# Two adaptively modulated layers: Mamba with FFN, differential attention with routed experts

A Trainium2 kernel in Tile, and a series of changes to it. Each change is traced through the code, then its result is given.

The kernel runs 256 tokens of width 1024 through a Mamba block, a gated FFN, differential attention and a mixture of eight experts, each joined to the residual `xr` through a gate. Weights stream through rings of raw fp32 tiles and are cut into F32R high and low parts, so that three matmuls stand for one fp32 product. The modulation vectors are built beside the main work: `ada_part` accumulates weight rows times `scol` in `acc`, `ada_cols` sums over partitions and adds the bias into `mcol`, and `ada_rows` spreads the gate columns over all partitions of `gate`. `slot`, `push` and `fin_piece` set the code order of these pieces, and Tile orders their accesses with semaphores. The expert part walks a list of weight items, with eight fixed PSUM banks `pb`, some of them lent out by `room` for gathers, transposes and the combination of expert outputs.

## The inputs

The reference program's inputs, by name, type and shape:

~~~text
x: float32 [1, 256, 1024]
c: float32 [1, 1024]
ada_w0: float32 [1024, 6144]
ada_b0: float32 [6144]
m_w_in: float32 [1024, 6176]
m_conv_w: float32 [4, 4096]
m_conv_b: float32 [4096]
m_dt_bias: float32 [32]
m_a_log: float32 [32]
m_d_skip: float32 [32]
m_norm_g: float32 [2048]
m_w_out: float32 [2048, 1024]
ffn_w_gate: float32 [1024, 2816]
ffn_w_up: float32 [1024, 2816]
ffn_w_down: float32 [2816, 1024]
ada_w1: float32 [1024, 6144]
ada_b1: float32 [6144]
a_w_qkv: float32 [1024, 3072]
a_lam_q1: float32 [64]
a_lam_k1: float32 [64]
a_lam_q2: float32 [64]
a_lam_k2: float32 [64]
a_subln_g: float32 [128]
a_w_o: float32 [1024, 1024]
moe_w_router: float32 [1024, 8]
moe_w_gate: float32 [8, 1024, 3584]
moe_w_up: float32 [8, 1024, 3584]
moe_w_down: float32 [8, 3584, 1024]
final_g: float32 [1024]
~~~

## The kernel

This version passes the check below. Parts that the changes do not touch are left out, as marked.

~~~python
import math
from contextlib import ExitStack
import concourse.bass as bass
import concourse.tile as tile
from concourse import mybir
from concourse._compat import with_exitstack
F32 = mybir.dt.float32
F32R = mybir.dt.float32r
BF = mybir.dt.bfloat16
I32 = mybir.dt.int32
AF = mybir.ActivationFunctionType
OP = mybir.AluOpType
AX = mybir.AxisListType
ET = mybir.EngineType
P = 128
T = 256
D = 1024
KD = D // P
NE = 8
NFC = 7
NF = 11
NEG = -1e30
EPS = 1e-6
@with_exitstack
def kernel_body(ctx: ExitStack, tc: tile.TileContext, a, out, stop=None, dbg=None):
    nc = tc.nc
    x_in, c_in = a["x"], a["c"]
    const = ctx.enter_context(tc.tile_pool(name="const", bufs=1))
    psum = ctx.enter_context(tc.tile_pool(name="psum", bufs=1, space=bass.MemoryType.PSUM))
    ringp = ctx.enter_context(tc.tile_pool(name="ring", bufs=1))
    wstack, mstack = ctx.enter_context(ExitStack()), ExitStack()
    gp = wstack.enter_context(tc.tile_pool(name="gates", bufs=1))
    wpool = dict(pool=wstack.enter_context(tc.tile_pool(name="wp", bufs=1)), size=1024, bufs=6, cut=False)
    mb = mstack.enter_context(tc.tile_pool(name="mamba", bufs=1))
    ctx.enter_context(tc.manual_schedule())
    groups = {}
    def banks(**g):
        groups.clear()
        groups.update({k: [list(v), 0] for k, v in g.items()})
    def bank(tag, shape=None, dt=F32):
        g = groups[tag]
        n = g[0][g[1] % len(g[0])]
        g[1] += 1
        t = psum.tile([P, 512 if dt == F32 else 1024], dt, name=f"ps{tag}", tag=f"bank{n}", bufs=1)
        if shape is None:
            return t
        n = math.prod(shape)
        if len(shape) == 1:
            return t[:, :n]
        names = "abcd"[:len(shape)]
        return t[:, :n].rearrange("p (" + " ".join(names) + ") -> p " + " ".join(names),
                                  **dict(zip(names, shape)))
    def emit(*chains):
        chains = [list(c) for c in chains if c]
        while chains:
            for c in chains:
                c.pop(0)()
            chains = [c for c in chains if c]
# ... lines 59 to 62 left out
    RAW = 6
    more = [None, 0, 0]
    spare = {}
    def unit(parts, *loads):
        return {"loads": loads, "parts": parts, "raw": None}
    def part(kind, u, x):
        if not any(u is v for v in units[-16:]):
            units.append(u)
        mic.append((kind, u, x))
    def gran(u, view):
        part("g", u, view)
    def ada(l, j, n):
        if n % 2 == 0:
            src = rows(a[f"ada_w{l}"], 2 * n * P, 4)[:, :, j * 512:(j + 1) * 512]
            ada_units[l, j, n // 2] = unit(2, *[((lambda r, i=i: kf(r, 4)[:, i:i + 2]), src[:, i:i + 2]) for i in (0, 2)])
        part("a", ada_units[l, j, n // 2], (l, j, n))
    ada_units = {}
    def fetch():
        while st["dma"] < len(units):
# ... lines 82 to 87 left out
            elif more[1] and more[2] % (RAW + more[1]) < more[1]:
                u["raw"] = more[0].tile([P, 2048], F32, name="raw", tag="more", bufs=more[1])
            else:
                u["raw"] = ringp.tile([P, 2048], F32, name="raw", tag="raw", bufs=RAW)
# ... lines 92 to 100 left out
    def part_done(u):
        u["parts"] -= 1
        if u["parts"] == 0:
            st["done"] += 1
        fetch()
    def split(src, n, cols=None):
# ... lines 107 to 111 left out
        wh = wpool["pool"].tile([P, size], F32R, name="wh", tag="wh", bufs=nb)
        wl = wpool["pool"].tile([P, size], F32R, name="wl", tag="wl", bufs=nb)
# ... lines 114 to 151 left out
    def flush(n=None):
        while pend and (n is None or pend[0][0] <= n):
            for f in pend.pop(0)[1]:
                f()
    def advance(limit=None, most=99):
        flush()
        return [c for _, _, c in parts(limit, most)]
    def push(*stages):
        pipe.append([s if isinstance(s, list) else [s] for s in stages])
    def slot(drip=5):
        fin_piece()
        flush()
        chains = []
        for kind, n, c in parts():
            if kind == "g":
                c[0]()
                pend.append((n, c[1:]))
            else:
                chains.append(c)
        now = []
        for p in pipe:
            c = p[0]
            if len(c) > drip:
                now.append(c[:drip])
                p[0] = c[drip:]
            else:
                now.append(p.pop(0))
        pipe[:] = [p for p in pipe if p]
        emit(*now, *chains)
    def drain():
        while pipe:
            emit(*[p.pop(0) for p in pipe])
            pipe[:] = [p for p in pipe if p]
# ... lines 185 to 193 left out
    def free(n=1):
        st["freed"] += n
    def rows(ap, r0, n):
        return ap[r0:r0 + n * P, :].rearrange("(k p) f -> p k f", p=P)
    def kf(r, k):
        return r.rearrange("p (k f) -> p k f", k=k)
# ... lines 200 to 213 left out
    jp = const.tile([P, P], I32, name="jp")
    nc.gpsimd.iota(jp, pattern=[[1, P]], base=0, channel_multiplier=-1)
    prm = mb.tile([49, P], F32, name="prm")
    ctmp = mb.tile([8, P], F32, name="ctmp")
    nc.sync.dma_start(ctmp, c_in.rearrange("b (k p) -> (b k) p", p=P))
    xr = const.tile([P, 2, D], F32, name="xr")
# ... lines 220 to 266 left out
    aparts = [(1, j, n) for j in range(len(ada_ffn) - 2, 12) for n in range(4)]
    def v_unit(c0, more=()):
        kgrans((w_qkv, c0, 512), more=more)
    v_unit(2048)
# ... lines 271 to 289 left out
    adab = mb.tile([96, P], F32, name="adab")
    for l in range(2):
        nc.scalar.dma_start(adab[48 * l:48 * l + 48, :], a[f"ada_b{l}"].rearrange("(k p) -> k p", p=P))
    prow = mb.tile([1, 96], F32, name="prow")
    for i, n in enumerate(("m_dt_bias", "m_a_log", "m_d_skip")):
        nc.scalar.dma_start(prow[:, i * 32:(i + 1) * 32], a[n][None, :])
    wr = const.tile([P, KD, NE], F32, name="wr")
    nc.scalar.dma_start(wr, rows(a["moe_w_router"], 0, KD))
    low = const.tile([P, NE, NE], F32, name="low")
    nc.gpsimd.iota(low, pattern=[[-1, NE], [1, NE]], base=0, channel_multiplier=0,
                   allow_small_or_imprecise_dtypes=True)
    ident = const.tile([P, P], F32, name="ident")
    nc.vector.tensor_scalar(ident, jp, 0.0, None, op0=OP.is_equal)
    ones = const.tile([P, P], F32, name="ones")
    nc.vector.memset(ones, 1.0)
    pcol = const.tile([P, 49], F32, name="pcol")
    scol = const.tile([P, KD], F32, name="scol")
    ps = bank("T")
    nc.tensor.transpose(ps[:, :8], ctmp, ident[:8, :8])
    nc.scalar.activation(scol, ps[:, :8], AF.Silu)
    mcol = const.tile([P, 2, 6, KD], F32, name="mcol")
    bcol = const.tile([P, 2, 6, KD], F32, name="bcol")
    gate = {(l, w): (gp if w == 2 else const).tile([P, D], F32, name=f"gate{l}{w}", tag=f"gate{w}", bufs=1)
            for l in range(2) for w in (2, 5)}
    accs_ = {}
    DV = {"ks": range(6)}
    def ada_part(u, l, j, n):
        rv = kf(u["raw"], 4)
        if n == 0:
            accs_[l, j] = ringp.tile([P, 512], F32, name="acc", tag="acc", bufs=2)
        acc = accs_[l, j]
        ks = [k for k in (2 * n, 2 * n + 1) if k in DV["ks"]]
        def f(k):
            if k == 0:
                nc.vector.tensor_scalar(acc, rv[:, 0, :], scol[:, 0:1], None, op0=OP.mult)
            else:
                nc.vector.scalar_tensor_tensor(acc, rv[:, k % 4, :], scol[:, k:k + 1], acc, op0=OP.mult, op1=OP.add)
        if n == 3 and len(DV["ks"]) == KD:
            fins.append((st["slot"] + 1, l, j))
        return [(lambda k=k: f(k)) for k in ks]
    acol = {}
    def ada_mm(l, j, ks):
# ... lines 332 to 336 left out
        for k in ks:
            for b in range(4):
                nc.tensor.matmul(acol[l, j][:, b:b + 1], rv[:, k - 4, b * P:(b + 1) * P], scol[:, k:k + 1],
                                 start=new and k == ks[0] and b == 0, stop=False, skip_group_check=True)
        if KD - 1 in ks:
            u["parts"] = 1
            part_done(u)
    def ada_cols(l, j):
        acc = accs_.pop((l, j))
        part = acol.pop((l, j), None)
        ps = bank("T") if part is None else part
        for b in range(4):
            nc.tensor.matmul(ps[:, b:b + 1], acc[:, b * P:(b + 1) * P], ones[:, 0:1], start=part is None, stop=True,
                             skip_group_check=part is not None)
        w, h = divmod(j, 2)
        dst = mcol[:, l, w, h * 4:h * 4 + 4]
        bias = bcol[:, l, w, h * 4:h * 4 + 4]
        if w in (1, 4):
            return [lambda: nc.vector.scalar_tensor_tensor(dst, ps[:, 0:4], 1.0, bias, op0=OP.add, op1=OP.add)]
        return [lambda: nc.vector.tensor_add(dst, ps[:, 0:4], bias)]
    def ada_rows(l, j):
        w, h = divmod(j, 2)
        ps = bank("T", [4, P])
        for b in range(4):
            nc.tensor.transpose(ps[:, b, :], mcol[:, l, w, 4 * h + b:4 * h + b + 1].to_broadcast([P, P]), ident)
        dst = gate[l, w][:, h * 512:(h + 1) * 512]
        return [lambda: nc.scalar.activation(dst, ps.rearrange("p b q -> p (b q)"), AF.Copy)]
    later = []
    def fin_piece():
        st["slot"] += 1
        if later and later[0][0] < st["slot"]:
            push(ada_rows(*later.pop(0)[1:]))
        elif fins and fins[0][0] < st["slot"]:
            l, j = fins.pop(0)[1:]
            if j // 2 in (2, 5):
                later.append((st["slot"] + 2, l, j))
            push([], ada_cols(l, j))
    def mm_ws(ps, w, hH, hL, ks=range(KD)):
        wh, wl = w
        for k in ks:
            nc.tensor.matmul(ps, wh[:, k, :], hH[:, k, :], start=k == 0, stop=False)
            nc.tensor.matmul(ps, wh[:, k, :], hL[:, k, :], start=False, stop=False)
            nc.tensor.matmul(ps, wl[:, k, :], hH[:, k, :], start=False, stop=k == KD - 1)
    def mm_ts(accs, w, y, first, last, tts=(0, 1)):
        wh, wl = w
        yh, yl = y
        for t in tts:
            s = slice(t * P, (t + 1) * P)
            for half in range(2):
                c = slice(half * 512, (half + 1) * 512)
                nc.tensor.matmul(accs[t][half], yh[:, s], wh[:, 0, c], start=first, stop=False)
                nc.tensor.matmul(accs[t][half], yh[:, s], wl[:, 0, c], start=False, stop=False)
            for half in range(2):
                c = slice(half * 512, (half + 1) * 512)
                nc.tensor.matmul(accs[t][half], yl[:, s], wh[:, 0, c], start=False, stop=last)
# ... lines 392 to 421 left out
    class Halves:
        def __init__(self, name):
            self.halves = [const.tile([P, 4, T], F32R, name=f"{name}{i}", tag=f"{name}{i}", bufs=1) for i in range(2)]
        def __getitem__(self, at):
            p, k, c = at
            if isinstance(k, slice):
# ... lines 428 to 437 left out
    stats = [const.tile([P, 8], F32, name=f"st{t}") for t in range(2)]
    def square_chain(t, junk, half):
        s = slice(half * 512, (half + 1) * 512)
        return lambda: nc.scalar.activation(junk[:, s], xr[:, t, s], AF.Square, accum_out=stats[t][:, half:half + 1])
# ... lines 442 to 458 left out
    def turn_x(t, xn, tag, q):
        ps = bank(tag, [4, P])
        for k in range(4):
            x, c = (xn[q], k * P) if isinstance(xn, list) else (xn, (4 * q + k) * P)
            nc.tensor.transpose(ps[:, k, :], x[:, c:c + P], ident)
        return ps
# ... lines 465 to 471 left out
    def boundary(accs, ys, g, scr, l, w):
        ws = [take() for _ in ys]
        n = len(ys)
        def mm(i, t):
            mm_ts(accs, ws[i], ys[i], False, i == n - 1, (t,))
        xn = [z[:, :D] for z in scr]
        junk = [z[:, D:] for z in scr]
        def h(t, q, dve):
            return h_chain(l, w, t, pt[q], kf(junk[t], KD), q, dve)
        emit(*advance(limit=wpool["bufs"], most=wpool["bufs"] - n))
        for i in range(n):
            mm(i, 0)
        emit(residual_chain(0, accs, g, xn[0], junk[0]))
        for i in range(n):
            mm(i, 1)
            free()
        if l is None:
            return w(residual_chain(1, accs, g, xn[1], junk[1]))
        c = advance(most=2)
        emit(*[x[:1] for x in c])
        emit(rms_chain(0, xn[0]))
        emit(*[x[1:] for x in c[:1]])
        pt = [turn_x(0, xn[0], "T", q) for q in range(2)]
        q0 = h(0, 0, ())
        emit(q0[:-1])
        emit(residual_chain(1, accs, g, xn[1], junk[1]))
        emit(q0[-1:])
        emit(*[x[1:] for x in c[1:]])
        emit(h(0, 1, ()))
        emit(*advance(most=1))
        emit(rms_chain(1, xn[1]))
        first(0)
        pt = [turn_x(1, xn[1], "T", q) for q in range(2)]
        emit(h(1, 0, (1, 3)), h(1, 1, (1, 3)))
        first(1)
        emit(*advance())
    def finish():
        for t in range(2):
            nc.sync.dma_start(out[0, t * P:(t + 1) * P, :], xr[:, t, :])
    with mstack:
        y3 = mb.tile([P, 16, T], F32, name="y3")
        scr = [y3.rearrange("p k q -> p (k q)")[:, t * 2 * D:(t + 1) * 2 * D] for t in range(2)]
        tri = mb.tile([P, P], F32, name="tri")
        nc.vector.tensor_scalar(tri, jp, 0.0, None, op0=OP.is_ge)
        identR = mb.tile([32, 32], F32R, name="identR")
        nc.vector.tensor_copy(identR, ident[:32, :32])
        negmask = mb.tile([P, 4, P], BF, name="negmask")
        for i in range(4):
            nc.vector.tensor_scalar(negmask[:, i, :], jp, 0.0, NEG, op0=OP.is_lt, op1=OP.mult)
        identb = mb.tile([P, P], BF, name="identb")
        nc.vector.tensor_scalar(identb, jp, 0.0, None, op0=OP.is_equal)
        cwr = mb.tile([P, P], F32, name="cwr", tag="xdd", bufs=2)
        nc.scalar.dma_start(cwr, a["m_conv_w"].rearrange("j (k p) -> (j k) p", p=P))
        wdt = mb.tile([P, KD, 32], F32, name="wdt", tag="E", bufs=4)
        nc.scalar.dma_start(wdt, rows(w_in, 0, KD)[:, :, 6144:6176])
        wdtH = mb.tile([P, KD, 32], F32R, name="wdtH", tag="E", bufs=4)
        wdtL = mb.tile([P, KD, 32], F32R, name="wdtL", tag="E", bufs=4)
        taps = mb.tile([P, 4, 32], F32, name="taps")
        bc = mb.tile([P, 96], F32, name="bc")
        dcol = mb.tile([P, 16], F32, name="dcol")
# ... lines 532 to 544 left out
        def norm_0(q, dve):
            return [h_chain(0, 0, t, pts[t][q], kf(scr[t][:, D:], KD), q, dve) for t in range(2)]
# ... lines 547 to 595 left out
        dt = mb.tile([P, 2, 32], F32, name="dt")
        dta = mb.tile([P, 2, 32], F32, name="dta")
        nacs = mb.tile([P, 2, 32], F32, name="nacs")
        dec0 = mb.tile([P, 32], F32, name="dec0")
        aH = mb.tile([32, T], F32R, name="aH")
        aL = mb.tile([32, T], F32R, name="aL")
        sm = mb.tile([P, 6, 64], F32, name="sm", tag="xdt", bufs=2)
        dtT = mb.tile([32, T], F32, name="dtT", tag="E", bufs=4)
# ... lines 604 to 610 left out
        def dt_2():
# ... lines 612 to 615 left out
            V = nc.vector
# ... lines 617 to 647 left out
        XS, BT, CT, SZ = {}, {}, {}, {}
        late = []
        def in_block(kind, b):
# ... lines 651 to 657 left out
            if kind == "z":
                t = SZ[b] = mb.tile([P, T], F32, name="sz", tag="sz", bufs=4)
# ... lines 660 to 662 left out
            t = mb.tile([P, T], F32, name=kind, tag=kind, bufs={"x": 7, "B": 4, "C": 4}[kind])
# ... lines 664 to 671 left out
        def silu(ts):
            for t in ts:
                nc.scalar.activation(t, t, AF.Silu)
                late.remove(t)
        S = {}
        def ssd_a(g, R):
# ... lines 678 to 687 left out
            xdt = mb.tile([P, 2, 4, 64], F32, name="xdt", tag="xdt", bufs=2)
            xdd = mb.tile([P, 4, 64], F32, name="xdd", tag="xdd", bufs=2)
            btc = mb.tile([P, 3, P], F32, name="btc", tag="btc", bufs=2)
# ... lines 691 to 695 left out
        def ssd_b(g, R):
            for b in range(2):
# ... lines 698 to 704 left out
                cx = mb.tile([P, 2, P], F32, name="cx", tag="cx", bufs=4)
# ... lines 706 to 708 left out
        def ssd_c(g, R):
            for b in range(2):
# ... lines 711 to 713 left out
                E = S[g]["E"][b] = mb.tile([P, 2, 2, P], F32, name="E", tag="E", bufs=4)
# ... lines 715 to 723 left out
            s = S[g]["st"] = mb.tile([P, T], F32, name="state", tag="state", bufs=2)
# ... lines 725 to 742 left out
        msq = mb.tile([P, 3, 4], F32, name="msq")
# ... lines 744 to 764 left out
        def ssd(j):
            g0, g1 = 2 * j, 2 * j + 1
            return {0: [(ssd_a, g0)], 1: [(ssd_b, g0), (ssd_a, g1)], 2: [(ssd_c, g0)], 3: [(ssd_b, g1)],
                    4: [(ssd_c, g1)], 5: [(ssd_e, g0)], 6: [(ssd_e, g1)], 7: [(ssd_f, g0)], 8: [(ssd_f, g1)], (10 if j == 3 else 11): [(ssd_h, j)]}
        Y = {}
        def split_y(k):
            th, tl, n = ("yh", "yl", 3) if k < 12 else ("B", "C", 4)
            yh = mb.tile([P, T], F32R, name="yh", tag=th, bufs=n)
            yl = mb.tile([P, T], F32R, name="yl", tag=tl, bufs=n)
# ... lines 774 to 810 left out
    with tc.tile_pool(name="ffn", bufs=1) as fb:
        banks(M=(2, 3), T=(6, 7), acc=(4, 5, 0, 1))
        accs = [[bank("acc") for _ in range(2)] for _ in range(2)]
        scr = [fb.tile([P, 2 * D], F32, name=f"nscr{i}") for i in range(2)]
        act = {}
        def halves(f, src):
            ah = fb.tile([P, T], F32R, name="ah", tag="ah", bufs=6)
            al = fb.tile([P, T], F32R, name="al", tag="al", bufs=6)
# ... lines 819 to 821 left out
        def glu(pg, pu, s):
            return lambda: nc.scalar.activation(s, pg, AF.Silu), lambda: nc.vector.tensor_mul(s, s, pu)
        def new_s():
            return fb.tile([P, T], F32, name="s", tag="s", bufs=4)
# ... lines 826 to 828 left out
        for i in range(1, NF):
            for b in range(2):
# ... lines 831 to 834 left out
                if i == 1 and b == 1:
                    ps = bank("T", [2, 2, P])
                    for t in range(2):
                        for f in range(2):
                            nc.tensor.transpose(ps[:, f, t, :], tok[t][:, f * P:(f + 1) * P], ident)
                    for f in range(2):
                        push(*halves(f, ps[:, f].rearrange("p t q -> p (t q)")))
                slot()
                mm_ws(pu, take(), hH, hL)
                free()
                s = new_s()
                push(*glu(pg, pu, s), *halves(2 * i + b, s))
                slot()
            if i < NF - 1:
                for b in range(2):
                    f = 2 * i - 2 + b
                    mm_ts(accs, take(), act[f], f == 0, False)
                    free()
                    slot()
        drain()
        boundary(accs, [act[f] for f in range(2 * NF - 4, 2 * NF)], gate[0, 5], scr, 1, 0)
        while fins or later or pipe:
            fin_piece()
            emit(*[p.pop(0) for p in pipe])
            pipe[:] = [p for p in pipe if p]
    if stop == "x0b":
        return finish()
    li = 0.8 - 0.6 * math.exp(-0.3)
    with tc.tile_pool(name="attn", bufs=1) as ab:
        banks(M=(0, 1), A=(4, 5, 2, 3), T=(6, 7))
        lamr = ab.tile([1, 4, 64], F32, name="lamr")
        for i, n in enumerate(("a_lam_q1", "a_lam_k1", "a_lam_q2", "a_lam_k2")):
            nc.scalar.dma_start(lamr[:, i, :], a[n][None, :])
        lw = ab.tile([1, 2, 64], F32, name="lw")
        l2 = ab.tile([1, 4], F32, name="l2")
        nlam = ab.tile([P, 1], F32, name="nlam")
        gsub = ab.tile([P, 1], F32, name="gsub")
        identb = ab.tile([P, P], BF, name="identb")
        strict = const.tile([P, P], BF, name="strict")
        onesb = const.tile([P, P], BF, name="onesb")
        maskb = ab.tile([P, P], BF, name="maskb")
# ... lines 876 to 887 left out
        def lam_2():
            ps = bank("T")
            nc.tensor.matmul(ps[:, 0:1], ones[0:1, :], l2[:, 3:4], start=True, stop=True)
            push(lambda: nc.vector.tensor_copy(nlam, ps[:, 0:1]))
        QT = ab.tile([P, 8, T], F32, name="QT")
        KT = ab.tile([P, 8, T], F32, name="KT")
        V = ab.tile([P, 2, D], F32, name="V")
        oT = ab.tile([P, 8, T], F32, name="oT")
        AT, OY, SQ = {}, {}, {}
        def att_a(h):
            mx = ab.tile([P, 4, 4], F32, name="mx", tag="mx", bufs=3)
            pr = AT[h] = [ab.tile([P, 2, P * (t + 1)], F32, name=f"pr{t}", tag=f"pr{t}", bufs=3) for t in range(2)]
# ... lines 900 to 926 left out
        def att_b(h):
# ... lines 928 to 932 left out
            t = AT[h] = ab.tile([P, 3, P], F32, name="attT", tag="attT", bufs=8)
            push(lambda: nc.scalar.activation(t, ps, AF.Copy))
        def att_c(h):
# ... lines 936 to 941 left out
            sq = SQ[h] = ab.tile([P, T], F32, name="sq", tag="sq", bufs=4)
            psf = ps.rearrange("p c q -> p (c q)")
            push([lambda: nc.scalar.activation(sq, psf, AF.Square), lambda: nc.vector.tensor_copy(oT[:, h, :], psf)])
        oms = ab.tile([P, 3, 16], F32, name="oms")
# ... lines 946 to 953 left out
        def att_e(h0):
# ... lines 955 to 958 left out
            for h in (h0, h0 + 1):
                o = oT[:, h, :]
                r = ps[:, h - h0].rearrange("p t q -> p (t q)")
                yh = ab.tile([P, T], F32R, name="oyh", tag="oyh", bufs=6)
                yl = ab.tile([P, T], F32R, name="oyl", tag="oyl", bufs=6)
# ... lines 964 to 975 left out
        def pieces(s):
            for f, *z in sched.get(s, []):
                f(*z)
        def v_out(pv, u):
            for t in range(2):
                push(lambda t=t: nc.scalar.activation(V[:, t, u * 512:(u + 1) * 512], pv[t], AF.Copy))
# ... lines 982 to 1011 left out
        wrs = const.tile([P, KD, NE], F32, name="wrs")
        lgb = const.tile([P, NE], F32, name="lgb")
        wrb = ab.tile([P, KD, NE], F32, name="wrb")
# ... lines 1015 to 1017 left out
        xT, xn0 = [], [ringp.tile([P, 512], F32, name="acc", tag="acc", bufs=2) for _ in range(2)]
        def logits(t):
            for k in range(KD):
                nc.tensor.matmul(lgps[:, t * P:(t + 1) * P], wrs[:, k, :], xT[t][:, k, :], start=k == 0, stop=k == KD - 1)
        def to_router(res):
            xT.extend(const.tile([P, KD, P], F32, name="xT", tag=f"h{z}0", bufs=1) for z in "HL")
            px = [turn_x(0, xr[:, 0, :], "T", q) for q in range(2)]
            r = rms_chain(0, xn0)
            for q in range(2):
                nc.scalar.activation(xT[0][:, 4 * q:4 * q + 4, :], px[q], AF.Copy)
            emit(r[:7])
            emit(r[7:-2], res[:2])
            nc.scalar.activation(xn0[0], xr[:, 0, :512], AF.Copy, scale=stats[0][:, 3:4])
            emit(res[2:])
            nc.scalar.activation(xn0[1], xr[:, 0, 512:], AF.Copy, scale=stats[0][:, 3:4])
        boundary(accs, [OY[k] for k in range(4, 8)], gate[1, 2], scr, None, to_router)
        lgps = bank("acc")[:NE, :T]
        logits(0)
        px = [turn_x(1, xr[:, 1, :], "A", q) for q in range(2)]
        while fins or later or pipe:
            fin_piece()
            emit(*[p.pop(0) for p in pipe])
            pipe[:] = [p for p in pipe if p]
    if stop == "x1a":
        return finish()
    wstack.close()
    ctx_w = ctx.enter_context(tc.tile_pool(name="wp2", bufs=1))
    with tc.tile_pool(name="moe", bufs=1) as eb:
        groups.clear()
        banks(X=(6, 7), L=(1, 2, 3))
        LEAD = 3
        raws = [ringp.tile([P, 2048], F32, name="raw", tag="raw", bufs=RAW) for _ in range(RAW)]
        whl = [[ctx_w.tile([P, 2048], F32R, name=n, tag=f"{n}{i}", bufs=1) for n in ("wh", "wl")] for i in range(LEAD + 1)]
        slots = eb.tile([P, 2, P], F32, name="slots")
        nc.gpsimd.iota(slots.rearrange("p a s -> p (a s)"), pattern=[[1, T]], base=0, channel_multiplier=0,
                       allow_small_or_imprecise_dtypes=True)
        ident2 = eb.tile([P, 64], F32, name="ident2")
        nc.vector.tensor_add(ident2, ident[:, :64], ident[:, 64:])
        lg = eb.tile([P, 2, NE], F32, name="lg")
        scr = eb.tile([P, 512], F32, name="scr", tag="sil", bufs=4)
        lgT = scr[:NE, :T]
        cmp1, cmp2 = (scr[:, T + i * P:T + i * P + P].rearrange("p (t e j) -> p t e j", t=2, e=NE) for i in range(2))
        rank = eb.tile([P, 2, NE], F32, name="rank")
        sel = eb.tile([P, 2, NE], F32, name="sel")
        selb = eb.tile([P, 2, NE], BF, name="selb")
        gts = eb.tile([P, 2, NE], F32, name="gts")
        pos = eb.tile([P, 2, NE], F32, name="pos")
        mx = eb.tile([P, 2], F32, name="mmx")
        x1 = eb.tile([P, D], F32, name="xn1")
# ... lines 1067 to 1100 left out
        cnt = eb.tile([P, 4, NE], F32, name="cnt")
        ints = eb.tile([P, NE + 1], F32, name="ints")
        inti = eb.tile([P, NE + 1], I32, name="inti")
        M = eb.tile([P, NE, NE], F32, name="M")
        m8 = eb.tile([P, NE, NE], F32, name="m8")
        m16 = eb.tile([P, 2, NE, NE], F32, name="m16")
        posr = eb.tile([P, 2, NE], F32, name="posr")
        gtsr = eb.tile([P, 2, NE], F32, name="gtsr")
        sq = [P, NE, NE]
        io = slots[:, 0, :NE]
        V = nc.vector
# ... lines 1112 to 1134 left out
        def expert_of(i):
            e = nc.sync.value_load(inti[0:1, i:i + 1], min_val=0, max_val=NE - 1)
            experts[i] = [a[f"moe_w_{w}"][bass.ds(e, 1)].rearrange("o r f -> (o r) f") for w in W3]
        class Feed:
            def __init__(self, units=()):
                self.units, self.sent, self.cut, self.low, self.took = list(units), 0, 0, 0, 0
            def copy(self):
                f = Feed(self.units)
                f.sent = self.sent
                return f
            def send(self, n):
                while self.sent < min(n, len(self.units)):
                    k, src = self.units[self.sent]
                    nc.sync.dma_start(kf(raws[self.sent % RAW], k), src)
                    self.sent += 1
            def high(self, n):
                while self.cut < min(n, len(self.units)):
                    i = self.cut
                    self.send(i + 1)
                    nc.scalar.activation(whl[i % (LEAD + 1)][0], raws[i % RAW], AF.Copy)
                    self.cut += 1
            def split(self, n):
                while self.low < min(n, len(self.units)):
                    i = self.low
                    self.high(i + 1)
# ... lines 1160 to 1163 left out
            def take(self):
                i = self.took
                self.took += 1
                return [kf(z, self.units[i][0]) for z in whl[i % (LEAD + 1)]]
        pb = [psum.tile([P, 512], F32, name=f"pb{i}", tag=f"bank{i}", bufs=1) for i in range(8)]
        NARROW, WIDE = (512,) * 7, (1024, 1024, 1024, 512)
        yscs = [eb.tile([P, D], F32, name=f"ysc{i}") for i in range(2)]
        xls = [eb.tile([P, KD, P], F32R, name="xg", tag=f"x{z}", bufs=1) for z in "HL"]
        places = [[const.tile([P, KD, P], F32R, name="xg", tag=f"h{z}{i}", bufs=1) for z in "HL"] for i in range(2)]
        places += [[xls[0], xls[1]], [xls[1], None]]
        places = [(xg, eb.tile([P, 2, P], F32, name=f"G{i}"), eb.tile([P, 2, P], F32, name=f"GT{i}"),
                   eb.tile([P, 1], F32, name=f"gsl{i}")) for i, xg in enumerate(places)]
        class Window:
            def __init__(self, i, kind, place, at, second=False):
                self.i, self.kind, self.second = i, kind, second
                self.xg, self.g, self.gt, self.gsl = places[place]
                self.ya = pb[4 + 2 * at:6 + 2 * at]
                self.ysc = yscs[at]
            def one_hot(self):
                z = slots[:, int(self.second), :]
                for t in range(2):
                    g, s = self.g[:, t, :], posr[:, t, self.i:self.i + 1]
                    if self.kind == "H":
                        V.tensor_scalar(g.rearrange("p (a s) -> p a s", a=2), z[:, None, :64].to_broadcast([P, 2, 64]), s,
                                        None, op0=OP.is_equal)
                    else:
                        V.tensor_scalar(g, z, s, None, op0=OP.is_equal)
            def gather(self, q, b):
                ps = b.rearrange("p (k s) -> p k s", k=4)
                for k in range(4):
                    for t in range(2):
                        x = x1[:, (4 * q + k) * P:(4 * q + k + 1) * P] if t else xn0[q][:, k * P:(k + 1) * P]
                        nc.tensor.matmul(ps[:, k, :], x, self.g[:, t, :], start=t == 0, stop=t == 1)
            def gathered(self, q, b):
                ps = b.rearrange("p (k s) -> p k s", k=4)
                xfs = [eb.tile([P, 2, P], F32, name="xf", tag=f"xf{e}", bufs=2) for e in range(2)]
                for k in range(2):
                    for e in range(2):
                        affine(xfs[e][:, k, :], ps[:, 2 * e + k, :], 1, 3, 4 * q + 2 * e + k, e)
                for e, xf in enumerate(xfs):
                    k0 = 4 * q + 2 * e
                    xh = self.xg[0][:, k0:k0 + 2, :]
                    if self.kind == "F":
                        nc.scalar.activation(xh, xf, AF.Copy)
                        V.tensor_sub(self.xg[1][:, k0:k0 + 2, :], xf, xh.bitcast(F32))
                    else:
                        nc.scalar.activation(xh[:, :, :64], xf[:, :, :64], AF.Copy)
                        V.tensor_sub(xh[:, :, 64:], xf[:, :, 64:], xh[:, :, :64].bitcast(F32))
            def scaled(self):
                for c in range(2):
                    s = slice(c * 512, (c + 1) * 512)
                    V.scalar_tensor_tensor(self.ysc[:, s], self.ya[c], self.gsl, gate[1, 5][:, s], op0=OP.mult,
                                           op1=OP.mult)
            def passes(self, p, xh, xl, wh, wl, first, last):
                mm = nc.tensor.matmul
                if self.kind == "F":
                    mm(p, xh, wh, start=first, stop=False)
                    mm(p, xl, wh, start=False, stop=False)
                    mm(p, xh, wl, start=False, stop=last)
                elif first:
                    mm(p, xh, wh, start=True, stop=False)
                    mm(p[:64], xh[:, :64], wl, start=False, stop=False)
                else:
                    mm(p[:64], xh[:, :64], wl, start=False, stop=False)
                    mm(p, xh, wh, start=False, stop=last)
            def products(self, ps, x, w, ks, first, last):
                wh, wl = w
                for n, k in enumerate(ks):
                    for f, p in enumerate(ps):
                        c = slice(f * 512, (f + 1) * 512)
                        self.passes(p, x[0][:, k, :], x[1][:, k, :] if x[1] is not None else None, wh[:, n, c], wl[:, n, c],
                                    first and n == 0, last and n == len(ks) - 1)
        def back(wins, bs):
            for i, w in enumerate(wins):
                for t in range(2):
                    n = 2 * i + t
                    nc.tensor.transpose(bs[0][:, n * P:(n + 1) * P], w.g[:, t, :], ident)
                for t in range(2):
                    nc.tensor.matmul(bs[1][:, i:i + 1], w.g[:, t, :], gtsr[:, t, w.i:w.i + 1], start=t == 0, stop=t == 1)
        def back_2(wins, bs):
            for i, w in enumerate(wins):
                V.tensor_copy(w.gt.rearrange("p t s -> p (t s)"), bs[0][:, 2 * i * P:2 * i * P + 2 * P])
                V.tensor_copy(w.gsl, bs[1][:, i:i + 1])
        def combine(wins, t, bs):
            for c in range(2):
                for i, w in enumerate(wins):
                    nc.tensor.matmul(bs[c], w.gt[:, t, :], w.ysc[:, c * 512:(c + 1) * 512], start=i == 0,
                                     stop=i == len(wins) - 1)
        def combined(t, bs):
            for c in range(2):
                x = xr[:, t, c * 512:(c + 1) * 512]
                V.tensor_add(x, x, bs[c])
        def gather(w, bs):
            for h in range(2):
                w.gather(h, bs[h])
        def gathered(w, bs):
            for h in range(2):
                w.gathered(h, bs[h])
        class Group:
            def __init__(self, form, who, nf, nh, widths):
                self.form, self.widths = form, widths
                f, h = nf % 2, 2 + nh % 2
                self.wins = [Window(who[0], "H", h, 0) if form == "H" else Window(who[0], "F", f, 0)]
                if form in "LD":
                    self.wins.append(Window(who[0], "FH"[form == "L"], 2 if form == "D" else h, 1, True))
                if form == "P":
                    self.wins.append(Window(who[1], "H", h, 1))
                self.both = form in "LD"
                self.items = []
                wins = list(range(len(self.wins)))
                turns = [[i] for i in wins] if form == "P" else [wins]
                order, end = [], len(widths) - 1
                for n in range(len(widths)):
                    order += [("g", n), ("u", n)]
                    if form == "P":
                        order += [("d", n)] if n < end - 1 else [("d", end - 1), ("d", end)] if n == end else []
                    else:
                        order += [("d", n - 1)] * (n > 0) + [("d", n)] * (n == end)
                for z, n in order:
                    self.items += [(z, n, s, v) for v in turns for s in range(widths[n] // 256)]
            def units(self):
                u = []
                for z, n, s, v in self.items:
                    ws = experts[self.wins[v[0]].i]
                    f0, w = sum(self.widths[:n]), self.widths[n]
                    if z == "d":
                        u.append((2, rows(ws[2], f0 + 256 * s, 2)))
                    else:
                        k = 2048 // w
                        u.append((k, rows(ws[z == "u"], s * k * P, k)[:, :, f0:f0 + w]))
                return u
            def ahead(self):
                return self.wins[:1] if self.form == "D" else self.wins
            def banks(self, z, i):
                if self.form == "P":
                    return pb[2 * i:2 * i + 2]
                if self.both:
                    return [pb[i + 2 * (z != "g")]]
                return pb[6:8] if z == "t" else pb[0:2] if z == "g" else pb[2:4]
            def halves(self, n):
                return range(self.widths[n] // 512)
            def room(self, z, n, s, v):
                last = s == self.widths[n] // 256 - 1
                if self.form == "P":
                    if n < 3 and s == 1 and (z, v[0]) in (("g", 1), ("u", 0)):
                        return pb[0:2] if z == "g" else pb[2:4]
                elif self.both:
                    if z == "u" and s == 1:
                        return pb[0:2]
                elif z == "u" and (s == 0 or s == 2):
                    return pb[6:8]
        def stream(work, feed, late=()):
            items = [(g, *z) for g in range(len(work)) for z in work[g].items]
            at_ = {}
            q = 0
            pend = []
            act, sil, turned = {}, {}, {}
            def at(phase, d, f, *z):
                at_.setdefault((q + d, phase), []).append(lambda: f(*z))
            def run(phase):
                for f in at_.pop((q, phase), []):
                    f()
            def gate_out(g, n, v):
                gr = work[g]
                for i in v:
                    for f in gr.halves(n):
                        s = sil[g, n, i, f, "g"] = eb.tile([P, 512], F32, name="sil", tag="sil", bufs=4)
                        nc.scalar.activation(s, gr.banks("g", i)[f], AF.Silu if gr.wins[i].kind == "F" else AF.Copy)
            def up_out(g, n, v):
                gr = work[g]
                for i in v:
                    for f in gr.halves(n):
# ... lines 1336 to 1339 left out
                        else:
                            s = sil[g, n, i, f, "u"] = eb.tile([P, 512], F32, name="sil", tag="sil", bufs=4)
# ... lines 1342 to 1355 left out
            def parted(g, n, v):
                gr = work[g]
                for i in v:
                    F = gr.wins[i].kind == "F"
                    if F:
                        if i and gr.both:
                            ah, al = act[g, n, i] = [z[:, 4:] for z in act[g, n, 0]]
                        else:
                            ah, al = act[g, n, i] = [eb.tile([P, 8, P], F32R, name=z, tag=z, bufs=2) for z in ("mah", "mal")]
                    for f in gr.halves(n):
# ... lines 1366 to 1371 left out
                        else:
                            y, x = [eb.tile([P, 2, P], F32, name="xf", tag=f"xf{e}", bufs=2).rearrange("p k s -> p (k s)")
# ... lines 1374 to 1377 left out
            def parted_2(g, n, v):
                gr = work[g]
                for i in v:
                    if gr.wins[i].kind == "H":
                        if gr.both:
                            ah = act[g, n, 0][0][:, 4:]
                        else:
                            ah = eb.tile([P, 8, P], F32R, name="mah", tag="mah", bufs=2)
# ... lines 1386 to 1391 left out
            def mm(g, z, n, s, v):
                gr = work[g]
                w = feed.take()
                last = s == gr.widths[n] // 256 - 1
                for i in v:
                    win = gr.wins[i]
                    if z == "d":
                        win.products(win.ya, act[g, n, i], w, (2 * s, 2 * s + 1), n == 0 and s == 0,
                                     n == len(gr.widths) - 1 and last)
                    else:
                        m = 2048 // gr.widths[n]
                        win.products(gr.banks(z, i)[:len(gr.halves(n))], win.xg, w, range(s * m, s * m + m), s == 0, last)
            def begin(g):
                gr = work[g]
                steps = []
                old = list(pend)
                pend.clear()
                if old:
                    for w in old:
                        at("a", 1, w.scaled)
                    for t in range(2):
                        steps.append((lambda bs, t=t: combine(old, t, bs), lambda bs, t=t: combined(t, bs)))
                nxt = work[g + 1].ahead() if g + 1 < len(work) else []
                def behind(bs):
                    back_2(gr.wins, bs)
                    for w in nxt:
                        w.one_hot()
                steps.append((lambda bs: back(gr.wins, bs), behind))
                for w in nxt:
                    steps.append((lambda bs, w=w: gather(w, bs), lambda bs, w=w: gathered(w, bs)))
                return steps
            g = -1
            while q < len(items) or at_:
                new = q < len(items) and items[q][0] != g
                if new:
                    g += 1
                    gr = work[g]
                    if g == 0:
                        bs = [pb[6:8], pb[2:4]]
                        if gr.form == "D":
                            gr.wins[1].one_hot()
# ... lines 1433 to 1454 left out
                if q < len(items):
                    _, z, n, s, v = items[q]
                    if s == gr.widths[n] // 256 - 1:
                        if z == "g":
                            at("a", 1, gate_out, g, n, v)
                        if z == "u":
# ... lines 1461 to 1464 left out
                            elif n < len(gr.widths) - 1:
                                d, d1, d2 = (2, 3, 3) if v == [0] else (1, 3, 4)
                            elif v == [0]:
                                d, d1, d2 = 2, 8, 8
                            else:
                                d, d1, d2 = 1, 3, 10
                            at("c", d, turn, g, n, v)
                            at("a", d1, parted, g, n, v)
                            at("a", d2, parted_2, g, n, v)
                    bs = gr.room(z, n, s, v)
                    if bs and steps:
                        f, f2 = steps.pop(0)
                        f(bs)
                        at("a", 1 if gr.both else 2, f2, bs)
                    if q + 1 == len(items) or items[q + 1][0] != g:
                        assert not steps
                        pend.extend(gr.wins)
                q += 1
            for w in pend:
                w.scaled()
            for t in range(2):
                combine(pend, t, pb[2 * t:2 * t + 2])
                combined(t, pb[2 * t:2 * t + 2])
        expert_of(0)
        head = Feed(Group("F", [0], 0, 0, NARROW).units()[:4])
        head.send(4)
        V.tensor_scalar(pos, pos, -1.0, None, op0=OP.add)
        V.tensor_mul(m16, M[:, None].to_broadcast(four), pos[:, :, None, :].to_broadcast(four))
        V.reduce_sum(posr, m16, axis=AX.X)
        emit(r[-2:])
# ... lines 1495 to 1498 left out
        ENG = {ET.PE: nc.tensor, ET.Activation: nc.scalar, ET.DVE: nc.vector, ET.SP: nc.sync}
        regs = {en: eng.value_load(inti[0:1, NE:NE + 1], min_val=0, max_val=3) for en, eng in ENG.items()}
        late = [lambda: V.tensor_mul(gts, gts, sel), lambda: V.reduce_sum(mx, gts, axis=AX.X), lambda: V.reciprocal(mx, mx),
                lambda: V.tensor_mul(gts, gts, mx[:, :, None].to_broadcast([P, 2, NE])),
                lambda: V.tensor_mul(m16, M[:, None].to_broadcast(four), gts[:, :, None, :].to_broadcast(four)),
                lambda: V.reduce_sum(gtsr, m16, axis=AX.X)]
        ARMS = ("F0 P14 P25 P36 H7", "L0 P14 P25 P36 H7", "L0 L1 P24 P35 H6 H7", "D0 D1 D2 F3 F4 F5 F6 H7")
# ... lines 1506 to 1517 left out
        junk = eb.tile([P, 512], F32, name="junk", tag="sil", bufs=4)
        fs = eb.tile([P, 5, 2], F32, name="fs")
# ... lines 1520 to 1534 left out
_INS = ['x', 'c', 'ada_w0', 'ada_b0', 'm_w_in', 'm_conv_w', 'm_conv_b', 'm_dt_bias', 'm_a_log', 'm_d_skip',
# ... lines 1536 to 1538 left out
def kernel(**inputs):
# ... lines 1540 to 1546 left out
    for name in _INS:
        arr = _np.ascontiguousarray(inputs[name])
        arrays[f"in_{name}_dram"] = arr
        args[name] = nc.dram_tensor(f"in_{name}_dram", arr.shape, _mybir.dt.from_np(arr.dtype),
                                    kind="ExternalInput").ap()
    out = nc.dram_tensor("out_0_dram", (1, 256, 1024), _mybir.dt.from_np(_np.dtype("float32")),
# ... lines 1553 to 1558 left out
~~~

## The check

Each version is built for the chip and then run in the instruction-level simulator with its race detector on. The run must end, and the outputs must be finite and agree with the reference within bounds. A version can fail by a data race (a PSUM bank conflict among them), a semaphore race, a deadlock, NaN or inf, wrong values, a read of memory that it has not written, or a refusal by the build. The simulator fills memory that was never written with NaN and refuses most reads of bytes that still belong to an earlier tile. Tile gives a tile its slot at its first write; tiles of one tag take their slots in the order in which the code first writes them, while other ready work may be reordered; a deadlock over slots is found when the kernel is built.

## Change 1, to the kernel above

This one passes the check and is taken as given; a later change starts from it.

~~~diff
--- before.py
+++ after.py
@@ -1034,7 +1034,7 @@
         lgps = bank("acc")[:NE, :T]
         logits(0)
         px = [turn_x(1, xr[:, 1, :], "A", q) for q in range(2)]
-        while fins or later or pipe:
+        while fins or pipe:
             fin_piece()
             emit(*[p.pop(0) for p in pipe])
             pipe[:] = [p for p in pipe if p]
~~~

## Change 2, to the kernel above

This one passes the check and is taken as given; a later change starts from it.

~~~diff
--- before.py
+++ after.py
@@ -315,6 +315,10 @@
     DV = {"ks": range(6)}
     def ada_part(u, l, j, n):
         rv = kf(u["raw"], 4)
+        if n == 0 and j in (4, 5, 10, 11):
+            c0 = j * 512
+            nc.gpsimd.dma_start(gate[l, j // 2][:, (j % 2) * 512:(j % 2) * 512 + 512],
+                                a[f"ada_b{l}"][None, c0:c0 + 512].to_broadcast([P, 512]))
         if n == 0:
             accs_[l, j] = ringp.tile([P, 512], F32, name="acc", tag="acc", bufs=2)
         acc = accs_[l, j]
~~~

## Change 3, to the kernel above

~~~diff
--- before.py
+++ after.py
@@ -1167,11 +1167,11 @@
                 return [kf(z, self.units[i][0]) for z in whl[i % (LEAD + 1)]]
         pb = [psum.tile([P, 512], F32, name=f"pb{i}", tag=f"bank{i}", bufs=1) for i in range(8)]
         NARROW, WIDE = (512,) * 7, (1024, 1024, 1024, 512)
-        yscs = [eb.tile([P, D], F32, name=f"ysc{i}") for i in range(2)]
+        yscs = [[eb.tile([P, 512], F32R, name=f"ysc{z}{i}") for z in "hl"] for i in range(2)]
         xls = [eb.tile([P, KD, P], F32R, name="xg", tag=f"x{z}", bufs=1) for z in "HL"]
         places = [[const.tile([P, KD, P], F32R, name="xg", tag=f"h{z}{i}", bufs=1) for z in "HL"] for i in range(2)]
         places += [[xls[0], xls[1]], [xls[1], None]]
-        places = [(xg, eb.tile([P, 2, P], F32, name=f"G{i}"), eb.tile([P, 2, P], F32, name=f"GT{i}"),
+        places = [(xg, eb.tile([P, 2, P], F32, name=f"G{i}"), eb.tile([P, 2, P], F32R, name=f"GT{i}"),
                    eb.tile([P, 1], F32, name=f"gsl{i}")) for i, xg in enumerate(places)]
         class Window:
             def __init__(self, i, kind, place, at, second=False):
@@ -1209,11 +1209,13 @@
                     else:
                         nc.scalar.activation(xh[:, :, :64], xf[:, :, :64], AF.Copy)
                         V.tensor_sub(xh[:, :, 64:], xf[:, :, 64:], xh[:, :, :64].bitcast(F32))
-            def scaled(self):
-                for c in range(2):
-                    s = slice(c * 512, (c + 1) * 512)
-                    V.scalar_tensor_tensor(self.ysc[:, s], self.ya[c], self.gsl, gate[1, 5][:, s], op0=OP.mult,
-                                           op1=OP.mult)
+            def scaled(self, c):
+                h, l = self.ysc
+                y = eb.tile([P, 512], F32, name="sil", tag="sil", bufs=4)
+                V.scalar_tensor_tensor(y, self.ya[c], self.gsl, gate[1, 5][:, c * 512:(c + 1) * 512], op0=OP.mult,
+                                       op1=OP.mult)
+                nc.scalar.activation(h, y, AF.Copy)
+                V.tensor_sub(l, y, h.bitcast(F32))
             def passes(self, p, xh, xl, wh, wl, first, last):
                 mm = nc.tensor.matmul
                 if self.kind == "F":
@@ -1244,15 +1246,15 @@
             for i, w in enumerate(wins):
                 V.tensor_copy(w.gt.rearrange("p t s -> p (t s)"), bs[0][:, 2 * i * P:2 * i * P + 2 * P])
                 V.tensor_copy(w.gsl, bs[1][:, i:i + 1])
-        def combine(wins, t, bs):
-            for c in range(2):
-                for i, w in enumerate(wins):
-                    nc.tensor.matmul(bs[c], w.gt[:, t, :], w.ysc[:, c * 512:(c + 1) * 512], start=i == 0,
-                                     stop=i == len(wins) - 1)
-        def combined(t, bs):
-            for c in range(2):
+        def combine(wins, c, bs):
+            for t in range(2):
+                p = [(w.gt[:, t, :], y) for w in wins for y in w.ysc]
+                for i, (g, y) in enumerate(p):
+                    nc.tensor.matmul(bs[t], g, y, start=i == 0, stop=i == len(p) - 1)
+        def combined(c, bs):
+            for t in range(2):
                 x = xr[:, t, c * 512:(c + 1) * 512]
-                V.tensor_add(x, x, bs[c])
+                V.tensor_add(x, x, bs[t])
         def gather(w, bs):
             for h in range(2):
                 w.gather(h, bs[h])
@@ -1310,6 +1312,8 @@
                 elif self.both:
                     if z == "u" and s == 1:
                         return pb[0:2]
+                elif (z, n, s) == ("g", 0, 1) and self.widths[0] > 512:
+                    return pb[2:4]
                 elif z == "u" and (s == 0 or s == 2):
                     return pb[6:8]
         def stream(work, feed, late=()):
@@ -1407,10 +1411,16 @@
                 old = list(pend)
                 pend.clear()
                 if old:
-                    for w in old:
-                        at("a", 1, w.scaled)
-                    for t in range(2):
-                        steps.append((lambda bs, t=t: combine(old, t, bs), lambda bs, t=t: combined(t, bs)))
+                    def half(c):
+                        for w in old:
+                            w.scaled(c)
+                    def done(c, bs):
+                        combined(c, bs)
+                        if c == 0:
+                            half(1)
+                    at("a", 1, half, 0)
+                    for c in range(2):
+                        steps.append((lambda bs, c=c: combine(old, c, bs), lambda bs, c=c: done(c, bs)))
                 nxt = work[g + 1].ahead() if g + 1 < len(work) else []
                 def behind(bs):
                     back_2(gr.wins, bs)
@@ -1480,11 +1490,11 @@
                         assert not steps
                         pend.extend(gr.wins)
                 q += 1
-            for w in pend:
-                w.scaled()
-            for t in range(2):
-                combine(pend, t, pb[2 * t:2 * t + 2])
-                combined(t, pb[2 * t:2 * t + 2])
+            for c in range(2):
+                for w in pend:
+                    w.scaled(c)
+                combine(pend, c, pb[2 * c:2 * c + 2])
+                combined(c, pb[2 * c:2 * c + 2])
         expert_of(0)
         head = Feed(Group("F", [0], 0, 0, NARROW).units()[:4])
         head.send(4)
~~~

The expert outputs are now scaled, split into F32R high and low tiles and combined by column half, with `pb[2:4]` lent as an extra room. Two things are to be checked: whether `half(1)` reads every pending window's `ya[1]` before `room` or new products reuse its bank, and whether `ysc` is refilled after the first `combine` and before the second.

`half(0)` runs in phase "a" at item 1 of a new group, and `half(1)` inside `done` for the first combine. The loop body has no `run` after `room`, so an item's phases precede its room. Pending outputs sit in `pb[4:6]` and, for a second window, `pb[6:8]`. A wide single-window group lends `pb[2:4]` at item 1; the previous group's last down products have already consumed what those banks held. `done` follows at item 3. Up products take `pb[2:4]`, and the second combine `pb[6:8]`, only at item 4. The narrow single, `F0` of `head`, starts with `pend` empty. In "P" the first combine and `half(1)` are at items 5 and 7, in "L" and "D" at 3 and 4. Down products start at item 16, 16 and 8, so each `ya[1]` is read in time.

The first combine reads `h` and `l`, `half(1)` rewrites them, and the second combine reads them at item 4, 9 or 7. Tile orders these accesses. The tail scales, combines and adds one `c` at a time. `GT` and `ysc` are both F32R, and `GT` holds only zeros and ones.

Verdict: it passes the check.

Result: the version passed the check.

## Change 4, on top of change 2

~~~diff
--- before.py
+++ after.py
@@ -347,6 +347,12 @@
             part_done(u)
     def ada_cols(l, j):
         acc = accs_.pop((l, j))
+        w, h = divmod(j, 2)
+        if w in (2, 5):
+            ps = bank("T")
+            nc.tensor.matmul(ps, ones, acc, start=True, stop=True)
+            dst = gate[l, w][:, h * 512:(h + 1) * 512]
+            return [lambda: nc.vector.tensor_add(dst, dst, ps)]
         part = acol.pop((l, j), None)
         ps = bank("T") if part is None else part
         for b in range(4):
@@ -857,7 +863,7 @@
                     slot()
         drain()
         boundary(accs, [act[f] for f in range(2 * NF - 4, 2 * NF)], gate[0, 5], scr, 1, 0)
-        while fins or later or pipe:
+        while fins or pipe:
             fin_piece()
             emit(*[p.pop(0) for p in pipe])
             pipe[:] = [p for p in pipe if p]
@@ -1038,7 +1044,7 @@
         lgps = bank("acc")[:NE, :T]
         logits(0)
         px = [turn_x(1, xr[:, 1, :], "A", q) for q in range(2)]
-        while fins or later or pipe:
+        while fins or pipe:
             fin_piece()
             emit(*[p.pop(0) for p in pipe])
             pipe[:] = [p for p in pipe if p]
~~~

For gate blocks, `ada_cols` now adds a ones-matmul sum of `acc` to `gate`, while `fin_piece` and `ada_rows` stay and both drain loops drop `later`. Two things are to be checked: whether `gate` holds the DMA's bias when `tensor_add` reads it, and whether any `ada_rows` that `fin_piece` still pushes reads only written columns of `mcol` and leaves `gate` correct.

The DMA of part `n == 0` fills the half of `gate[l, j // 2]` that starts at `(j % 2) * 512`. `ada_cols` runs from `fins`, fed at `n == 3`, and its `tensor_add` names the same half through `divmod(j, 2)`. Tile sees a read after a write and makes the add wait, so the bias is there.

`fin_piece` still executes `later.append((st["slot"] + 2, l, j))` for a gate block and three slots on pushes `ada_rows`. That function transposes `mcol[:, l, w, 4 * h + b:4 * h + b + 1]` for four values of `b`. The printed writers of `mcol` are the last two returns of `ada_cols`, and for `w` of 2 and 5 the function now returns before them. These columns were never written and hold NaN in all 128 partitions.

Broadcast to `[P, P]` and transposed, they fill all 4 × 128 columns of the `bank("T", [4, P])` tile with NaN. Dropping `later` from the drain loops does not prevent this, since `slot` also calls `fin_piece`. On a chip the `AF.Copy` would overwrite the finished gate with leftover bytes.

Verdict: it produces NaN or inf.

Result: the version produced NaN or inf.

~~~text
NonfiniteError: psT_1407 has 65536 nan elements, 100%
~~~

## Change 5, on top of change 1

~~~diff
--- before.py
+++ after.py
@@ -343,6 +343,12 @@
             part_done(u)
     def ada_cols(l, j):
         acc = accs_.pop((l, j))
+        w, h = divmod(j, 2)
+        if w in (2, 5):
+            ps = bank("T")
+            nc.tensor.matmul(ps, ones, acc, start=True, stop=True)
+            dst = gate[l, w][:, h * 512:(h + 1) * 512]
+            return [lambda: nc.vector.tensor_add(dst, dst, ps)]
         part = acol.pop((l, j), None)
         ps = bank("T") if part is None else part
         for b in range(4):
@@ -354,22 +360,10 @@
         if w in (1, 4):
             return [lambda: nc.vector.scalar_tensor_tensor(dst, ps[:, 0:4], 1.0, bias, op0=OP.add, op1=OP.add)]
         return [lambda: nc.vector.tensor_add(dst, ps[:, 0:4], bias)]
-    def ada_rows(l, j):
-        w, h = divmod(j, 2)
-        ps = bank("T", [4, P])
-        for b in range(4):
-            nc.tensor.transpose(ps[:, b, :], mcol[:, l, w, 4 * h + b:4 * h + b + 1].to_broadcast([P, P]), ident)
-        dst = gate[l, w][:, h * 512:(h + 1) * 512]
-        return [lambda: nc.scalar.activation(dst, ps.rearrange("p b q -> p (b q)"), AF.Copy)]
-    later = []
     def fin_piece():
         st["slot"] += 1
-        if later and later[0][0] < st["slot"]:
-            push(ada_rows(*later.pop(0)[1:]))
-        elif fins and fins[0][0] < st["slot"]:
+        if fins and fins[0][0] < st["slot"]:
             l, j = fins.pop(0)[1:]
-            if j // 2 in (2, 5):
-                later.append((st["slot"] + 2, l, j))
             push([], ada_cols(l, j))
     def mm_ws(ps, w, hH, hL, ks=range(KD)):
         wh, wl = w
@@ -853,7 +847,7 @@
                     slot()
         drain()
         boundary(accs, [act[f] for f in range(2 * NF - 4, 2 * NF)], gate[0, 5], scr, 1, 0)
-        while fins or later or pipe:
+        while fins or pipe:
             fin_piece()
             emit(*[p.pop(0) for p in pipe])
             pipe[:] = [p for p in pipe if p]
~~~

Gate blocks now get a ones-matmul sum of `acc` added in place to `gate` by `ada_cols`, and `ada_rows` and `later` are removed. Two things are to be checked: whether `acc` holds all `KD` products of a gate block when the matmul sums it, and whether `gate[l, w]` already holds the bias when `tensor_add` reads `dst`.

`ada_part` selects `ks = [k for k in (2 * n, 2 * n + 1) if k in DV["ks"]]`. Parts 0 to 2 give k of 0 to 5, all inside `range(6)`. Part 3 queues `fins` only if `len(DV["ks"]) == KD`, so k of 6 and 7 are in `acc` too. `fin_piece` pops the entry two slots later at the soonest, behind the chain that computes them. The matmul with `ones` then puts each column's sum over 128 partitions into every partition. The first place holds.

The new `nc.vector.tensor_add(dst, dst, ps)` reads `dst`, a half of `gate[l, w]`. The printed writer of that half was the `AF.Copy` in `ada_rows`, which the diff deletes. No other printed line writes the tile: there is no memset and no DMA in front of the add. For layer 0 and `w` of 2, the add therefore reads 512 columns of `gate[0, 2]` that nothing has written.

A second fault lies behind it: `bias` is used only after the early return, so the gates would lack it. The unwritten operand is met first, and on a chip its leftover bytes would enter the gate.

Verdict: it reads memory that it has not written, or goes out of bounds.

Result: the version read memory that it had not written, or went out of bounds.

~~~text
RuntimeError: Attempt to read data for sbuf tensor gate02_126 (id: 26) accessed memory that's uninitialized
~~~
